# A change to a kernel

A Trainium2 kernel in Tile. Each change is traced through the code before it is run; then its result is given, and at the end why.

## The inputs

From the reference program:

~~~python
D_MODEL = 1024
BATCH = 1
SEQ = 1024
DEPTH = 1
CHUNK = 64
N_MIXERS = 2
EXPAND = 2
D_INNER = EXPAND * D_MODEL
SC_WIDTH = 3
SSD_HEAD_DIM = 64
SSD_HEADS = D_INNER // SSD_HEAD_DIM
SSD_GROUPS = 8
SSD_HPG = SSD_HEADS // SSD_GROUPS
SSD_STATE = 128
SSD_CONV = 4
SSD_XBC = D_INNER + 2 * SSD_GROUPS * SSD_STATE
SSD_IN = D_INNER + SSD_XBC + SSD_HEADS
N_SC_LAYERS = (DEPTH + N_MIXERS - 1) // N_MIXERS
N_SSD_LAYERS = DEPTH // N_MIXERS
EPS = 1e-6
kernel_name = "hybrid_shortconv_ssd_sandwich"
_drawn_inputs = setup_inputs
def setup_inputs(seed: int = 0) -> dict:
    key = jax.random.key(seed)
    ks = jax.random.split(key, 16)
    f32 = jnp.float32
    x = jax.random.normal(ks[0], (BATCH, SEQ, D_MODEL), f32)
    pre_norm = 1.0 + 0.02 * jax.random.normal(ks[1], (DEPTH, D_MODEL), f32)
    post_norm = 1.0 + 0.02 * jax.random.normal(ks[2], (DEPTH, D_MODEL), f32)
    sc_w_in = jax.random.normal(ks[3], (N_SC_LAYERS, D_MODEL, 4 * D_INNER), f32) * D_MODEL ** -0.5
    sc_conv_w = jax.random.normal(ks[4], (N_SC_LAYERS, SC_WIDTH, D_INNER), f32) * SC_WIDTH ** -0.5
    sc_w_out = jax.random.normal(ks[5], (N_SC_LAYERS, D_INNER, D_MODEL), f32) * D_INNER ** -0.5
    ssd_w_in = jax.random.normal(ks[6], (N_SSD_LAYERS, D_MODEL, SSD_IN), f32) * D_MODEL ** -0.5
    ssd_conv_w = jax.random.normal(ks[7], (N_SSD_LAYERS, SSD_CONV, SSD_XBC), f32) * SSD_CONV ** -0.5
    ssd_conv_b = 0.01 * jax.random.normal(ks[8], (N_SSD_LAYERS, SSD_XBC), f32)
    dt0 = jnp.exp(jax.random.uniform(ks[9], (N_SSD_LAYERS, SSD_HEADS), f32,
                                     math.log(1e-3), math.log(1e-1)))
    ssd_dt_bias = dt0 + jnp.log(-jnp.expm1(-dt0))
    ssd_a_log = jnp.log(jax.random.uniform(ks[10], (N_SSD_LAYERS, SSD_HEADS), f32, 1.0, 16.0))
    ssd_d_skip = 1.0 + 0.1 * jax.random.normal(ks[11], (N_SSD_LAYERS, SSD_HEADS), f32)
    ssd_norm = 1.0 + 0.02 * jax.random.normal(ks[12], (N_SSD_LAYERS, D_INNER), f32)
    ssd_w_out = jax.random.normal(ks[13], (N_SSD_LAYERS, D_INNER, D_MODEL), f32) * D_INNER ** -0.5
    return {"x": x, "pre_norm": pre_norm, "post_norm": post_norm,
            "sc_w_in": sc_w_in, "sc_conv_w": sc_conv_w, "sc_w_out": sc_w_out,
            "ssd_w_in": ssd_w_in, "ssd_conv_w": ssd_conv_w, "ssd_conv_b": ssd_conv_b,
            "ssd_dt_bias": ssd_dt_bias, "ssd_a_log": ssd_a_log, "ssd_d_skip": ssd_d_skip,
            "ssd_norm": ssd_norm, "ssd_w_out": ssd_w_out}
def setup_inputs(seed=0):
    import zlib
    import numpy as np
    out = dict(_drawn_inputs(seed))
    spreads = {}
    factors = {}
    for name, (base, spread) in spreads.items():
        noise = np.random.default_rng([zlib.crc32(name.encode()), seed]).standard_normal(out[name].shape)
        drawn = base * np.exp(spread * noise) if base else spread * noise
        out[name] = __import__('jax').numpy.asarray(drawn.astype(out[name].dtype))
    for name, factor in factors.items():
        out[name] = (out[name] * factor).astype(out[name].dtype)
    return out
~~~

## The kernel

This version passes the check below.

~~~python
from contextlib import ExitStack
import concourse.bass as bass
import concourse.tile as tile
from concourse import mybir
from concourse.masks import make_identity
from concourse._compat import with_exitstack
F32 = mybir.dt.float32
F32R = mybir.dt.float32r
BF16 = mybir.dt.bfloat16
AF = mybir.ActivationFunctionType
ALU = mybir.AluOpType
EPS = 1e-6
WARM = 20
@with_exitstack
def kernel_body(
    ctx: ExitStack,
    tc: tile.TileContext,
    x: bass.AP,
    pre_norm: bass.AP,
    post_norm: bass.AP,
    w_in: bass.AP,
    conv_w: bass.AP,
    w_out: bass.AP,
    out: bass.AP,
):
    nc = tc.nc
    P = 128
    _, L, D = x.shape
    CI = w_out.shape[1]
    NT = L // P
    NK = D // P
    NC = CI // P
    HB = 512
    NE = D // HB
    TAPS = conv_w.shape[1]
    KH = NK // 2
    TH = NT // 2
    Z, BG, CG, V = 0, 1, 2, 3
    assert L == 2 * HB and D == 2 * HB and NK == NT == 8
    xf = x.rearrange("b l d -> (b l) d")
    of = out.rearrange("b l d -> (b l) d")
    wiv = w_in[0].rearrange("(k p) n -> p k n", p=P)
    wov = w_out[0].rearrange("(c p) n -> p c n", p=P)
    const = ctx.enter_context(tc.tile_pool(name="const", bufs=1))
    small = ctx.enter_context(tc.tile_pool(name="small", bufs=2))
    up = ctx.enter_context(tc.tile_pool(name="up", bufs=7))
    wp = ctx.enter_context(tc.tile_pool(name="wp", bufs=3))
    raw = ctx.enter_context(tc.tile_pool(name="raw", bufs=3))
    psum = ctx.enter_context(tc.tile_pool(name="psum", bufs=8, space=bass.MemoryType.PSUM))
    dram = ctx.enter_context(tc.tile_pool(name="dram", bufs=1, space=bass.MemoryType.DRAM))
    ctx.enter_context(tc.manual_schedule())
    def bank(name):
        return psum.tile([P, HB], F32, tag="bank", name=name)
    def flat(t):
        return t.rearrange("p a b -> p (a b)")
    ident = const.tile([P, P], F32, tag="ident", name="ident")
    eps_t = const.tile([P, 1], F32, tag="eps_t", name="eps_t")
    cw = const.tile([P, TAPS * NC], F32, tag="cw", name="cw")
    y_d = dram.tile([P, NC, L], F32, tag="y_d", name="y_d")
    def rstd_start(ss, name, n=1):
        sd = small.tile([P, n], F32, tag=f"sd{n}", name=f"sd_{name}")
        nc.scalar.activation(sd, ss, AF.Sqrt, bias=eps_t)
        return sd, ss, name, n
    def rstd_finish(started):
        sd, ss, name, n = started
        def col(tag):
            return small.tile([P, n], F32, tag=f"{tag}{n}", name=f"{tag}_{name}")
        ve, r0, r2, nt, hr, rs = (col(tag) for tag in ("ve", "r0", "r2", "nt", "hr", "rs"))
        nc.vector.tensor_scalar(ve, ss, EPS, None, op0=ALU.add)
        nc.vector.reciprocal(r0, sd)
        nc.vector.tensor_mul(r2, r0, r0)
        nc.vector.tensor_scalar(hr, r0, -0.5, None, op0=ALU.mult)
        nc.vector.tensor_mul(nt, r2, ve)
        nc.vector.scalar_tensor_tensor(rs, nt, 3.0, hr, op0=ALU.subtract, op1=ALU.mult)
        return rs
    PAIRS = [(c, tys) for c in range(NC) for tys in ((CG, V), (Z, BG))]
    raws, sums, wt = {}, {}, {}
    def fetch(p, rows=(0, 1)):
        if p >= len(PAIRS):
            return
        c, tys = PAIRS[p]
        if p not in raws:
            raws[p] = raw.tile([P, 2, NK, P], F32, tag="raw", name=f"raw_{p}")
        for n in rows:
            c0 = tys[n] * CI + c * P
            nc.sync.dma_start(raws[p][:, n], wiv[:, :, c0 : c0 + P])
    def add_s(p, part):
        if p >= len(PAIRS):
            return
        r = raws[p]
        a11, a12, a21, a22 = (flat(r[:, n, k * KH : (k + 1) * KH]) for n in (0, 1) for k in (0, 1))
        if part == 0:
            sums[p] = raw.tile([P, 4, HB], F32, tag="sum", name=f"sum_{p}", bufs=1)
        s = sums[p]
        if part == 0:
            nc.gpsimd.tensor_add(s[:, 1], a21, a22)
            nc.gpsimd.tensor_sub(s[:, 0], s[:, 1], a11)
        else:
            nc.gpsimd.tensor_sub(s[:, 2], a11, a21)
            nc.gpsimd.tensor_sub(s[:, 3], a12, s[:, 0])
    def split(src, hi, lo):
        nc.scalar.copy(hi, src)
        nc.vector.tensor_sub(lo, src, hi.bitcast(F32))
    def split_w(p, part):
        if p >= len(PAIRS):
            return
        n = 2 * HB if part < 3 else HB
        tag = "w8" if part < 3 else "w4"
        t = wp.tile([P, 2, n], F32R, tag=tag, name=f"w{part}_{p}", bufs=3 if part < 3 else 2)
        if part == 0:
            src = flat(raws[p][:, 0])
        elif part == 3:
            src = flat(raws[p][:, 1, KH:])
        else:
            src = flat(sums[p][:, 2 * (part - 1) : 2 * part])
        split(src, t[:, 0], t[:, 1])
        wt[p, part] = t
    WHERE = {"a": (0, 0), "b": (0, HB), "c": (1, 0), "e": (1, HB), "d": (2, 0), "f": (2, HB), "g": (3, 0)}
    ORDER = "abcedfg"
    UH, UL = {}, {}
    def new_u(i):
        u = up.tile([P, 2, KH, HB], F32R, tag="u", name=f"u_{i}")
        UH[i], UL[i] = u[:, 0], u[:, 1]
    for i in ORDER[:-1]:
        new_u(i)
    banks = {}
    def product(p, i, ks=None):
        part, off = WHERE[i]
        w = wt[p, part]
        which = {"b": "y", "e": "v", "f": "v"}.get(i, "x")
        first = i in "abe"
        if first and (p, which) not in banks:
            banks[p, which] = bank(f"p{which}_{p}")
        ps = banks[p, which]
        for k in range(KH) if ks is None else ks:
            hi = w[:, 0, off + k * P : off + (k + 1) * P]
            lo = w[:, 1, off + k * P : off + (k + 1) * P]
            last = k == KH - 1
            nc.tensor.matmul(ps, lo, UH[i][:, k], start=first and k == 0, stop=False, skip_group_check=True)
            nc.tensor.matmul(ps, hi, UL[i][:, k], start=False, stop=False, skip_group_check=True)
            nc.tensor.matmul(ps, hi, UH[i][:, k], start=False, stop=last, skip_group_check=True)
    sn, cvs = {}, {}
    def snap(p, i):
        t = snp.tile([P, HB], F32, tag="sn", name=f"sn{i}_{p}", bufs=5)
        nc.scalar.copy(t, banks[p, "v" if i == "e" else "x"])
        sn[p, i] = t
    def tap(c, j):
        i = j * NC + c
        return cw[:, i : i + 1]
    def after(p, i):
        c = p // 2
        x_, v_ = banks[p, "x"], banks.get((p, "v"))
        if i in "ace":
            snap(p, i)
        if i == "b":
            t = sn[p, "a"]
            nc.vector.tensor_add(t, banks[p, "y"], t)
            if p % 2:
                nc.scalar.activation(t, t, AF.Silu)
        elif i == "d":
            t = sn[p, "e"]
            nc.vector.tensor_add(t, x_, t)
            if p % 2:
                nc.gpsimd.tensor_mul(t, t, cvs[c][:, HB:])
        elif i == "f":
            t = sn[p, "c"]
            nc.vector.tensor_add(t, v_, t)
            if p % 2:
                nc.scalar.activation(t, t, AF.Silu)
                nc.gpsimd.tensor_mul(cvs[c][:, HB:], t, sn[p, "e"])
            else:
                nc.gpsimd.tensor_mul(gpad[:, TAPS - 1 + HB :], t, sn[p, "e"])
        elif i == "g":
            if p % 2:
                cv = cvs[c][:, :HB]
                nc.vector.tensor_mul(cv, x_, cv)
                nc.vector.tensor_mul(cv, cv, sn[p, "a"])
                nc.sync.dma_start(y_d[:, c], cvs.pop(c))
            else:
                nc.vector.tensor_mul(gpad[:, TAPS - 1 : TAPS - 1 + HB], x_, sn[p, "a"])
                conv(c)
    idle = small.tile([P, P], F32, tag="idle", name="idle", bufs=1)
    nc.vector.memset(idle, 0.0)
    nc.gpsimd.memset(eps_t, EPS)
    make_identity(nc, ident)
    warm = small.tile([P, 1], F32, tag="sd1", name="warm")
    nc.scalar.activation(warm, eps_t, AF.Sqrt)
    mixed = ExitStack()
    snp = mixed.enter_context(tc.tile_pool(name="snp", bufs=1, reuse_waits="tile"))
    head = ExitStack()
    hp = head.enter_context(tc.tile_pool(name="head", bufs=1, reuse_waits="tile"))
    xa = hp.tile([P, TH, D], F32, tag="xa", name="xa")
    xb = up.tile([P, TH, D], F32, tag="u", name="xb")
    xs = [xa[:, t] for t in range(TH)] + [xb[:, t] for t in range(TH)]
    rows = wp.tile([P, 2, P], F32, tag="w4", name="rows", bufs=2)
    grow, cw_rows = rows[:NK, 0], rows[: TAPS * NC, 1]
    junk = wp.tile([P, D], F32, tag="w4", name="junk", bufs=2)
    sq = small.tile([P, NT], F32, tag="sq", name="sq", bufs=1)
    gcol = small.tile([P, NK], F32, tag="gcol", name="gcol", bufs=1)
    def load_x(t):
        nc.sync.dma_start(xs[t], xf[t * P : (t + 1) * P, :])
    load_x(0)
    nc.sync.dma_start(grow, pre_norm.rearrange("a (k p) -> (a k) p", p=P))
    for t in range(1, TH):
        load_x(t)
    fetch(0)
    for t in range(TH, NT):
        load_x(t)
    nc.sync.dma_start(cw_rows, conv_w[0].rearrange("t (c p) -> (t c) p", p=P))
    fetch(1)
    fetch(2)
    pw = bank("pw")
    for _ in range(WARM):
        nc.tensor.matmul(pw[:, :P], idle, idle, start=True, stop=True)
    pg = bank("pg")
    nc.tensor.transpose(pg[:, :NK], grow, ident[:NK, :NK])
    nc.vector.tensor_copy(gcol, pg[:, :NK])
    def square(t):
        nc.scalar.activation(junk, xs[t], AF.Square, scale=D ** -0.5, accum_out=sq[:, t : t + 1])
    def root(ts):
        return rstd_start(sq[:, ts[0] : ts[-1] + 1], f"pre{ts[0]}", len(ts))
    def col(half, k):
        return half[:, :, k * P : (k + 1) * P]
    def by_tile(a):
        return a.rearrange("p (t l) -> p t l", t=TH)
    pk = {}
    def high(i, kk, src, scale):
        nc.scalar.activation(UH[i][:, kk], src, AF.Copy, scale=scale)
    def low(i, kk, src, scale):
        nc.vector.scalar_tensor_tensor(
            UL[i][:, kk], src, scale, UH[i][:, kk].bitcast(F32), op0=ALU.mult, op1=ALU.subtract
        )
    def keep(k, scalar):
        g = gcol[:, k : k + 1]
        if scalar:
            nc.scalar.activation(col(xa, k), by_tile(pk[k]), AF.Copy, scale=g)
        else:
            nc.vector.tensor_scalar(col(xa, k), by_tile(pk[k]), g, None, op0=ALU.mult)
    def turn(k, t):
        if k not in pk:
            pk[k] = bank(f"pk_{k}")
        nc.tensor.transpose(pk[k][:, t * P : (t + 1) * P], xs[t][:, k * P : (k + 1) * P], ident)
    plain_w = {}
    def split_plain(p, n):
        if (p, n) == (1, 1):
            t = raw.tile([P, 2, D], F32R, tag="sum", name=f"wn{n}_{p}", bufs=1)
        else:
            t = wp.tile([P, 2, D], F32R, tag="w8", name=f"wn{n}_{p}", bufs=3)
        split(flat(raws[p][:, n]), t[:, 0], t[:, 1])
        plain_w[p, n] = t
    def plain(p, n, half, part):
        i = "abef"[2 * half + part]
        if (p, n, half) not in banks:
            banks[p, n, half] = bank(f"pp_{p}_{n}_{half}")
        ps, w = banks[p, n, half], plain_w[p, n]
        for kk in range(KH):
            k = part * KH + kk
            hi, lo = (w[:, h, k * P : (k + 1) * P] for h in (0, 1))
            nc.tensor.matmul(ps, lo, UH[i][:, kk], start=part == 0 and kk == 0, stop=False, skip_group_check=True)
            nc.tensor.matmul(ps, hi, UL[i][:, kk], start=False, stop=False, skip_group_check=True)
            nc.tensor.matmul(ps, hi, UH[i][:, kk], start=False, stop=kk == KH - 1, skip_group_check=True)
    def plain_snap(p, n):
        t = snp.tile([P, HB], F32, tag="sn", name=f"sp{n}_{p}", bufs=5)
        nc.scalar.copy(t, banks[p, n, 0])
        sn[p, n] = t
    def plain_add(p, n):
        nc.vector.tensor_add(sn[p, n], banks[p, n, 1], sn[p, n])
    for t in range(TH):
        square(t)
        rs = rstd_finish(root([t]))
        nc.vector.tensor_scalar(xs[t], xs[t], rs, None, op0=ALU.mult)
        for k in range(NK - 1):
            turn(k, t)
    split_plain(0, 0)
    def high_k(k):
        high("ab"[k // KH], k % KH, pk[k], gcol[:, k : k + 1])
    def low_k(k):
        low("ab"[k // KH], k % KH, pk[k], gcol[:, k : k + 1])
    high_k(0)
    low_k(0)
    keep(0, True)
    for k in (1, 2, 3):
        high_k(k)
        low_k(k)
        if k == 2:
            keep(1, False)
    split_plain(0, 1)
    plain(0, 0, 0, 0)
    for t in range(TH):
        turn(NK - 1, t)
    plain(0, 1, 0, 0)
    square(TH)
    for k in range(KH, NK):
        high_k(k)
        low_k(k)
        if k == 4:
            keep(2, False)
        if k == 5:
            square(TH + 1)
            keep(3, False)
        if k == 6:
            keep(4, True)
            keep(5, False)
        if k == 7:
            square(TH + 2)
            keep(6, True)
            keep(7, False)
    plain_snap(0, 0)
    plain_snap(0, 1)
    plain(0, 0, 0, 1)
    plain(0, 1, 0, 1)
    square(TH + 3)
    started = root(list(range(TH, NT)))
    rs = rstd_finish(started)
    dg = small.tile([P, TH, P], F32, tag="dg", name="dg", bufs=1)
    for t in range(TH):
        nc.vector.tensor_scalar(dg[:, t], ident, rs[:, t : t + 1], None, op0=ALU.mult)
    for n in (0, 1):
        split_plain(1, n)
    def turn2(kk):
        both = []
        for k in (kk, kk + KH):
            pt = bank(f"pt_{k}")
            for t in range(TH):
                nc.tensor.matmul(
                    pt[:, t * P : (t + 1) * P], xb[:, t, k * P : (k + 1) * P], dg[:, t], start=True, stop=True,
                    skip_group_check=True,
                )
            both.append(pt)
        return both
    def second(kk, p12, p22):
        t1, t2, b11 = col(xb, kk), col(xb, kk + KH), col(xa, kk)
        g1, g2 = gcol[:, kk : kk + 1], gcol[:, kk + KH : kk + KH + 1]
        nc.vector.scalar_tensor_tensor(t1, by_tile(p12), g1, b11, op0=ALU.mult, op1=ALU.subtract)
        high("f", kk, p22, g2)
        nc.vector.scalar_tensor_tensor(t2, by_tile(p22), g2, t1, op0=ALU.mult, op1=ALU.subtract)
        nc.scalar.copy(by_tile(UH["e"][:, kk]), t1)
        low("f", kk, p22, g2)
        nc.vector.tensor_sub(by_tile(UL["e"][:, kk]), t1, by_tile(UH["e"][:, kk]).bitcast(F32))
    for kk, (n, part) in enumerate(((0, 0), (1, 0), (0, 1), (1, 1))):
        plain(1, n, 0, part)
        ptk = turn2(kk)
        if part == 0:
            plain_snap(1, n)
        second(kk, *ptk)
    def cols4(half, q, j):
        ks = slice((q * KH + 2 * j) * P, (q * KH + 2 * j + 2) * P)
        return half[:, :, ks].rearrange("p t (k l) -> p k t l", k=2)
    def t_split(i, half, q):
        for j in range(2):
            hi, lo = (u[i][:, 2 * j : 2 * j + 2].rearrange("p k (t l) -> p k t l", t=TH) for u in (UH, UL))
            src = cols4(half, q, j)
            nc.scalar.copy(hi, src)
            nc.vector.tensor_sub(lo, src, hi.bitcast(F32))
    def t_sub(q):
        for j in range(2):
            b, t2 = cols4(xa, q, j), cols4(xb, 1, j)
            if q == 0:
                nc.gpsimd.tensor_sub(b, t2, b)
            else:
                nc.gpsimd.tensor_sub(b, b, t2)
    for n in (0, 1):
        for part in (0, 1):
            plain(1, n, 1, part)
    t_sub(0)
    t_split("c", xb, 1)
    t_sub(1)
    t_split("d", xa, 0)
    new_u("g")
    t_split("g", xa, 1)
    plain_add(1, 0)
    plain_add(1, 1)
    pc = bank("pcw")
    nc.tensor.transpose(pc[:, : TAPS * NC], cw_rows, ident[: TAPS * NC, : TAPS * NC])
    nc.scalar.copy(cw, pc[:, : TAPS * NC])
    head.close()
    tmp = mixed.enter_context(tc.tile_pool(name="tmp", bufs=1, reuse_waits="tile"))
    gpad = tmp.tile([P, TAPS - 1 + L], F32, tag="gpad", name="gpad")
    nc.vector.memset(gpad[:, : TAPS - 1], 0.0)
    fetch(3)
    fetch(4)
    add_s(2, 0)
    split_w(2, 0)
    for n in (0, 1):
        for part in (0, 1):
            plain(0, n, 1, part)
    add_s(2, 1)
    split_w(2, 3)
    plain_add(0, 0)
    plain_add(0, 1)
    def conv(c):
        cv = tmp.tile([P, L], F32, tag="cv", name=f"cv_{c}", bufs=2)
        nc.scalar.activation(cv, gpad[:, :L], AF.Copy, scale=tap(c, 0))
        for j in range(1, TAPS):
            nc.vector.scalar_tensor_tensor(
                cv, gpad[:, j : j + L], tap(c, j), cv, op0=ALU.mult, op1=ALU.add
            )
        cvs[c] = cv
    cg0 = snp.tile([P, HB], F32, tag="sn", name="cg0", bufs=5)
    nc.scalar.copy(cg0, banks[0, 0, 0])
    nc.vector.tensor_mul(gpad[:, TAPS - 1 : TAPS - 1 + HB], banks[0, 1, 0], cg0)
    nc.vector.tensor_mul(gpad[:, TAPS - 1 + HB :], sn[0, 0], sn[0, 1])
    split_w(2, 1)
    conv(0)
    z0 = snp.tile([P, HB], F32, tag="sn", name="z0", bufs=5)
    nc.scalar.activation(z0, banks[1, 0, 0], AF.Silu)
    nc.scalar.activation(sn[1, 0], sn[1, 0], AF.Silu)
    nc.vector.tensor_mul(cvs[0][:, :HB], banks[1, 1, 0], cvs[0][:, :HB])
    nc.vector.tensor_mul(cvs[0][:, :HB], cvs[0][:, :HB], z0)
    nc.vector.tensor_mul(cvs[0][:, HB:], cvs[0][:, HB:], sn[1, 1])
    nc.vector.tensor_mul(cvs[0][:, HB:], cvs[0][:, HB:], sn[1, 0])
    nc.sync.dma_start(y_d[:, 0], cvs.pop(0))
    split_w(2, 2)
    wos, yts, wraws, yraws = {}, {}, {}, {}
    most, last = slice(0, NC - 1), slice(NC - 1, NC)
    def split_wo(j):
        r = wraws.pop(j)
        if j < 6:
            t = up.tile([P, 2, 2, D], F32R, tag="u", name=f"wo_{j}")
            ts = [t[:, 0], t[:, 1]]
        else:
            ts = []
            for n in range(2):
                pool, tag = (wp, "w8") if 2 * j + n == 12 else (p2, "wo")
                ts.append(pool.tile([P, 2, D], F32R, tag=tag, name=f"wo_{j}_{n}", bufs=3))
        for n in range(2):
            split(r[:, n], ts[n][:, 0], ts[n][:, 1])
            wos[2 * j + n] = ts[n]
    def fetch_wo(j):
        wraws[j] = raw.tile([P, 2, D], F32, tag="raw", name=f"wor_{j}")
        nc.sync.dma_start(wraws[j], wov[:, 2 * j : 2 * j + 2])
    def fetch_y(t, cs):
        if t not in yraws:
            tag, n = ("raw", 3) if t == 0 else ("sum", 1)
            yraws[t] = raw.tile([P, NC, P], F32, tag=tag, name=f"yr_{t}", bufs=n)
        nc.sync.dma_start(yraws[t][:, cs], y_d[:, cs, t * P : (t + 1) * P])
    def split_y(t, cs):
        if t not in yts:
            if t % 3 == 0:
                u = up.tile([P, 2, NC, P], F32R, tag="u", name=f"y_{t}")
                yts[t] = u[:, 0], u[:, 1]
            else:
                pool, tag = ((wp, "w8"), (raw, "raw"))[t % 3 - 1]
                yts[t] = [pool.tile([P, NC, P], F32R, tag=tag, name=f"y{h}_{t}", bufs=3) for h in "hl"]
        hi, lo = yts[t]
        split(yraws[t][:, cs], hi[:, cs], lo[:, cs])
    END = len(PAIRS) - 1
    for p in range(2, len(PAIRS)):
        for i in ORDER:
            product(p, i)
            after(p, i)
            q = p + 1
            if i == "a" and p < END:
                add_s(q, 0)
                if p + 3 <= END:
                    fetch(p + 3)
                elif p == END - 2:
                    fetch_wo(0)
            if p == END:
                if i == "a":
                    fetch_wo(1)
                    fetch_y(1, most)
                elif i == "b":
                    split_y(0, most)
                elif i == "c":
                    split_wo(0)
                    fetch_wo(2)
                elif i == "e":
                    split_wo(1)
                    fetch_wo(3)
                elif i == "d":
                    split_y(1, most)
                elif i == "f":
                    split_wo(2)
                    fetch_wo(4)
            elif i == "b":
                split_w(q, 0)
                add_s(q, 1)
            elif i == "e":
                split_w(q, 1)
                if p == END - 1:
                    fetch_y(0, most)
            elif i == "f":
                split_w(q, 2)
            elif i == "g":
                split_w(q, 3)
    mixed.close()
    p2 = ctx.enter_context(tc.tile_pool(name="p2", bufs=1, reuse_waits="tile"))
    gpost = wp.tile([P, D], F32, tag="w4", name="gpost", bufs=2)
    nc.sync.dma_start(gpost, post_norm.broadcast_to([P, D]))
    for t in (0, 1):
        fetch_y(t, last)
    split_wo(3)
    fetch_wo(5)
    split_wo(4)
    fetch_wo(6)
    for t in (0, 1):
        split_y(t, last)
    fetch_wo(7)
    for j in range(5, NC // 2):
        split_wo(j)
    xr = raw.tile([P, 2, D], F32, tag="raw", name="xr")
    ot = wp.tile([P, NE, HB], F32, tag="w4", name="ot", bufs=2)
    pss = {}
    every = slice(0, NC)
    def out_banks(t):
        pss[t] = [bank(f"po_{t}_{e}") for e in range(NE)]
    def out_mm(t, c):
        hi, lo = yts[t]
        wo = wos[c]
        for e, ps in enumerate(pss[t]):
            es = slice(e * HB, (e + 1) * HB)
            nc.tensor.matmul(ps, lo[:, c], wo[:, 0, es], start=c == 0, stop=False)
            nc.tensor.matmul(ps, hi[:, c], wo[:, 1, es], start=False, stop=False)
            nc.tensor.matmul(ps, hi[:, c], wo[:, 0, es], start=False, stop=c == NC - 1)
    def load_res(t):
        nc.sync.dma_start(xr[:, t % 2], xf[t * P : (t + 1) * P, :])
    def finish(t):
        so = small.tile([P, NE], F32, tag="so", name=f"so_{t}")
        for e, ps in enumerate(pss[t]):
            jk = p2.tile([P, HB], BF16, tag="jk", name=f"jk_{t}_{e}")
            nc.scalar.activation(jk, ps, AF.Square, scale=D ** -0.5, accum_out=so[:, e : e + 1])
        ss = small.tile([P, 1], F32, tag="ss", name=f"ss_{t}")
        nc.vector.tensor_add(ss, so[:, 0:1], so[:, 1:2])
        rs = rstd_finish(rstd_start(ss, f"post{t}"))
        for e, ps in enumerate(pss[t]):
            es = slice(e * HB, (e + 1) * HB)
            r = xr[:, t % 2, es]
            nc.vector.scalar_tensor_tensor(ot[:, e], ps, rs, gpost[:, es], op0=ALU.mult, op1=ALU.mult)
            if t < NT - 1:
                nc.gpsimd.tensor_add(r, ot[:, e], r)
            else:
                nc.vector.tensor_add(r, ot[:, e], r)
            nc.sync.dma_start(of[t * P : (t + 1) * P, es], r)
    load_res(0)
    load_res(1)
    fetch_y(2, every)
    split_y(2, every)
    fetch_y(3, every)
    out_banks(0)
    out_banks(1)
    for c in range(NC):
        for t in (0, 1):
            out_mm(t, c)
    for t in (0, 1):
        finish(t)
    for t in range(2, NT):
        load_res(t)
        out_banks(t)
        for c in range(NC):
            out_mm(t, c)
        if t + 1 < NT:
            split_y(t + 1, every)
            if t + 2 < NT:
                fetch_y(t + 2, every)
        finish(t)
_INS = ["x", "pre_norm", "post_norm", "sc_w_in", "sc_conv_w", "sc_w_out"]
def kernel(**inputs):
    import numpy as np
    import concourse.bacc as bacc
    from concourse.bass_utils import run_bass_kernel_spmd
    nc = bacc.Bacc("TRN2", target_bir_lowering=False, num_devices=1)
    arrays, args = {}, []
    for name in _INS:
        a = np.ascontiguousarray(inputs[name])
        arrays[f"in_{name}"] = a
        args.append(
            nc.dram_tensor(f"in_{name}", a.shape, mybir.dt.from_np(a.dtype), kind="ExternalInput").ap()
        )
    shape = arrays["in_x"].shape
    args.append(nc.dram_tensor("out_0", shape, F32, kind="ExternalOutput").ap())
    with tile.TileContext(nc) as tc:
        kernel_body(tc, *args)
    r = run_bass_kernel_spmd(nc, [arrays], core_ids=[0])
    return r.results[0]["out_0"]
~~~

## The check

Each version is built for the chip and then run in the instruction-level simulator with its race detector on. The run must end, and the outputs must be finite and agree with the reference within bounds. A version can fail by a data race, a semaphore race, a deadlock, NaN or inf, wrong values, a read of memory that it has not written, or a refusal by the build. The simulator fills memory that was never written with NaN and refuses most reads of bytes that still belong to an earlier tile. Tile gives a tile its slot at its first write; tiles of one tag take their slots in the order in which the code first writes them, while other ready work may be reordered; a deadlock over slots is found when the kernel is built.

## Change 1, to the kernel above

~~~diff
--- before.py
+++ after.py
@@ -10,7 +10,7 @@
 AF = mybir.ActivationFunctionType
 ALU = mybir.AluOpType
 EPS = 1e-6
-WARM = 20
+WARM = 14
 @with_exitstack
 def kernel_body(
     ctx: ExitStack,
@@ -190,13 +190,15 @@
     head = ExitStack()
     hp = head.enter_context(tc.tile_pool(name="head", bufs=1, reuse_waits="tile"))
     xa = hp.tile([P, TH, D], F32, tag="xa", name="xa")
+    bt = flat(xa).rearrange("p (q k l) -> p q k l", q=2, k=KH)
     xb = up.tile([P, TH, D], F32, tag="u", name="xb")
     xs = [xa[:, t] for t in range(TH)] + [xb[:, t] for t in range(TH)]
-    rows = wp.tile([P, 2, P], F32, tag="w4", name="rows", bufs=2)
+    rows = wp.tile([P, 2 + TH, P], F32, tag="w4", name="rows", bufs=2)
     grow, cw_rows = rows[:NK, 0], rows[: TAPS * NC, 1]
     junk = wp.tile([P, D], F32, tag="w4", name="junk", bufs=2)
     sq = small.tile([P, NT], F32, tag="sq", name="sq", bufs=1)
     gcol = small.tile([P, NK], F32, tag="gcol", name="gcol", bufs=1)
+    dg = [rows[:, 2:], small.tile([P, TH, P], F32, tag="dg", name="dg", bufs=1)]
     def load_x(t):
         nc.sync.dma_start(xs[t], xf[t * P : (t + 1) * P, :])
     load_x(0)
@@ -206,48 +208,54 @@
     fetch(0)
     for t in range(TH, NT):
         load_x(t)
+    fetch(1)
     nc.sync.dma_start(cw_rows, conv_w[0].rearrange("t (c p) -> (t c) p", p=P))
-    fetch(1)
     fetch(2)
     pw = bank("pw")
-    for _ in range(WARM):
-        nc.tensor.matmul(pw[:, :P], idle, idle, start=True, stop=True)
-    pg = bank("pg")
-    nc.tensor.transpose(pg[:, :NK], grow, ident[:NK, :NK])
-    nc.vector.tensor_copy(gcol, pg[:, :NK])
+    def stir(n):
+        for _ in range(n):
+            nc.tensor.matmul(pw[:, :P], idle, idle, start=True, stop=True, skip_group_check=True)
     def square(t):
         nc.scalar.activation(junk, xs[t], AF.Square, scale=D ** -0.5, accum_out=sq[:, t : t + 1])
-    def root(ts):
-        return rstd_start(sq[:, ts[0] : ts[-1] + 1], f"pre{ts[0]}", len(ts))
-    def col(half, k):
-        return half[:, :, k * P : (k + 1) * P]
+    def square_v(t):
+        nc.vector.scalar_tensor_tensor(
+            flat(UL["e"][:, :2]), xs[t], 1.0 / D, xs[t], op0=ALU.mult, op1=ALU.mult, accum_out=sq[:, t : t + 1]
+        )
+    def diag(ts):
+        rs = rstd_finish(rstd_start(sq[:, ts[0] : ts[-1] + 1], f"pre{ts[0]}", len(ts)))
+        for j, t in enumerate(ts):
+            nc.vector.tensor_scalar(dg[t // TH][:, t % TH], ident, rs[:, j : j + 1], None, op0=ALU.mult)
+    pk = {}
+    def turn(k, t):
+        if (k, t // TH) not in pk:
+            pk[k, t // TH] = bank(f"pk_{k}_{t // TH}")
+        q = t % TH
+        nc.tensor.matmul(
+            pk[k, t // TH][:, q * P : (q + 1) * P], xs[t][:, k * P : (k + 1) * P], dg[t // TH][:, q],
+            start=True, stop=True, skip_group_check=True,
+        )
+    def col(k):
+        return xb[:, :, k * P : (k + 1) * P]
     def by_tile(a):
         return a.rearrange("p (t l) -> p t l", t=TH)
-    pk = {}
-    def high(i, kk, src, scale):
-        nc.scalar.activation(UH[i][:, kk], src, AF.Copy, scale=scale)
-    def low(i, kk, src, scale):
+    def high(i, kk, src, k):
+        nc.scalar.activation(UH[i][:, kk], src, AF.Copy, scale=gcol[:, k : k + 1])
+    def low(i, kk, src, k):
         nc.vector.scalar_tensor_tensor(
-            UL[i][:, kk], src, scale, UH[i][:, kk].bitcast(F32), op0=ALU.mult, op1=ALU.subtract
+            UL[i][:, kk], src, gcol[:, k : k + 1], UH[i][:, kk].bitcast(F32), op0=ALU.mult, op1=ALU.subtract
         )
-    def keep(k, scalar):
-        g = gcol[:, k : k + 1]
-        if scalar:
-            nc.scalar.activation(col(xa, k), by_tile(pk[k]), AF.Copy, scale=g)
+    plain_w = {}
+    def tile_plain(p, n):
+        if (p, n) == (1, 1):
+            plain_w[p, n] = raw.tile([P, 2, D], F32R, tag="sum", name=f"wn{n}_{p}", bufs=1)
         else:
-            nc.vector.tensor_scalar(col(xa, k), by_tile(pk[k]), g, None, op0=ALU.mult)
-    def turn(k, t):
-        if k not in pk:
-            pk[k] = bank(f"pk_{k}")
-        nc.tensor.transpose(pk[k][:, t * P : (t + 1) * P], xs[t][:, k * P : (k + 1) * P], ident)
-    plain_w = {}
-    def split_plain(p, n):
-        if (p, n) == (1, 1):
-            t = raw.tile([P, 2, D], F32R, tag="sum", name=f"wn{n}_{p}", bufs=1)
-        else:
-            t = wp.tile([P, 2, D], F32R, tag="w8", name=f"wn{n}_{p}", bufs=3)
-        split(flat(raws[p][:, n]), t[:, 0], t[:, 1])
-        plain_w[p, n] = t
+            plain_w[p, n] = wp.tile([P, 2, D], F32R, tag="w8", name=f"wn{n}_{p}", bufs=3)
+    def high_plain(p, n):
+        tile_plain(p, n)
+        nc.scalar.copy(plain_w[p, n][:, 0], flat(raws[p][:, n]))
+    def low_plain(p, n):
+        t = plain_w[p, n]
+        nc.vector.tensor_sub(t[:, 1], flat(raws[p][:, n]), t[:, 0].bitcast(F32))
     def plain(p, n, half, part):
         i = "abef"[2 * half + part]
         if (p, n, half) not in banks:
@@ -256,120 +264,115 @@
         for kk in range(KH):
             k = part * KH + kk
             hi, lo = (w[:, h, k * P : (k + 1) * P] for h in (0, 1))
-            nc.tensor.matmul(ps, lo, UH[i][:, kk], start=part == 0 and kk == 0, stop=False, skip_group_check=True)
+            nc.tensor.matmul(ps, hi, UH[i][:, kk], start=part == 0 and kk == 0, stop=False, skip_group_check=True)
             nc.tensor.matmul(ps, hi, UL[i][:, kk], start=False, stop=False, skip_group_check=True)
-            nc.tensor.matmul(ps, hi, UH[i][:, kk], start=False, stop=kk == KH - 1, skip_group_check=True)
+            nc.tensor.matmul(ps, lo, UH[i][:, kk], start=False, stop=kk == KH - 1, skip_group_check=True)
     def plain_snap(p, n):
         t = snp.tile([P, HB], F32, tag="sn", name=f"sp{n}_{p}", bufs=5)
         nc.scalar.copy(t, banks[p, n, 0])
         sn[p, n] = t
     def plain_add(p, n):
         nc.vector.tensor_add(sn[p, n], banks[p, n, 1], sn[p, n])
+    def rebuild(q):
+        for j in range(2):
+            ks = slice(2 * j, 2 * j + 2)
+            i = "ab"[q]
+            nc.vector.tensor_add(bt[:, q, ks], UH[i][:, ks].bitcast(F32), UL[i][:, ks].bitcast(F32))
+    stir(WARM)
     for t in range(TH):
         square(t)
-        rs = rstd_finish(root([t]))
-        nc.vector.tensor_scalar(xs[t], xs[t], rs, None, op0=ALU.mult)
+        diag([t])
         for k in range(NK - 1):
             turn(k, t)
-    split_plain(0, 0)
-    def high_k(k):
-        high("ab"[k // KH], k % KH, pk[k], gcol[:, k : k + 1])
-    def low_k(k):
-        low("ab"[k // KH], k % KH, pk[k], gcol[:, k : k + 1])
-    high_k(0)
-    low_k(0)
-    keep(0, True)
+        if t == 0:
+            pg = pw[:, P : P + NK]
+            nc.tensor.transpose(pg, grow, ident[:NK, :NK])
+            nc.vector.tensor_copy(gcol, pg)
+        stir(6)
+    high_plain(0, 0)
+    def read_k(k):
+        i, kk = "ab"[k // KH], k % KH
+        high(i, kk, pk[k, 0], k)
+        low(i, kk, pk[k, 0], k)
+    read_k(0)
+    low_plain(0, 0)
     for k in (1, 2, 3):
-        high_k(k)
-        low_k(k)
-        if k == 2:
-            keep(1, False)
-    split_plain(0, 1)
+        read_k(k)
+    high_plain(0, 1)
+    low_plain(0, 1)
     plain(0, 0, 0, 0)
     for t in range(TH):
         turn(NK - 1, t)
+    read_k(4)
+    plain_snap(0, 0)
     plain(0, 1, 0, 0)
-    square(TH)
-    for k in range(KH, NK):
-        high_k(k)
-        low_k(k)
-        if k == 4:
-            keep(2, False)
-        if k == 5:
-            square(TH + 1)
-            keep(3, False)
-        if k == 6:
-            keep(4, True)
-            keep(5, False)
-        if k == 7:
-            square(TH + 2)
-            keep(6, True)
-            keep(7, False)
-    plain_snap(0, 0)
+    for k in (5, 6, 7):
+        read_k(k)
     plain_snap(0, 1)
     plain(0, 0, 0, 1)
     plain(0, 1, 0, 1)
-    square(TH + 3)
-    started = root(list(range(TH, NT)))
-    rs = rstd_finish(started)
-    dg = small.tile([P, TH, P], F32, tag="dg", name="dg", bufs=1)
-    for t in range(TH):
-        nc.vector.tensor_scalar(dg[:, t], ident, rs[:, t : t + 1], None, op0=ALU.mult)
+    square(TH)
+    square_v(TH + 1)
+    square(TH + 2)
+    square_v(TH + 3)
+    diag(list(range(TH, NT)))
     for n in (0, 1):
-        split_plain(1, n)
+        high_plain(1, n)
+        low_plain(1, n)
+    rebuild(0)
     def turn2(kk):
-        both = []
         for k in (kk, kk + KH):
-            pt = bank(f"pt_{k}")
-            for t in range(TH):
-                nc.tensor.matmul(
-                    pt[:, t * P : (t + 1) * P], xb[:, t, k * P : (k + 1) * P], dg[:, t], start=True, stop=True,
-                    skip_group_check=True,
-                )
-            both.append(pt)
-        return both
-    def second(kk, p12, p22):
-        t1, t2, b11 = col(xb, kk), col(xb, kk + KH), col(xa, kk)
+            for t in range(TH, NT):
+                turn(k, t)
+    def second(kk):
+        t1, t2 = col(kk), col(kk + KH)
+        p12, p22 = pk[kk, 1], pk[kk + KH, 1]
         g1, g2 = gcol[:, kk : kk + 1], gcol[:, kk + KH : kk + KH + 1]
-        nc.vector.scalar_tensor_tensor(t1, by_tile(p12), g1, b11, op0=ALU.mult, op1=ALU.subtract)
-        high("f", kk, p22, g2)
+        nc.vector.scalar_tensor_tensor(t1, by_tile(p12), g1, by_tile(bt[:, 0, kk]), op0=ALU.mult, op1=ALU.subtract)
+        high("f", kk, p22, kk + KH)
         nc.vector.scalar_tensor_tensor(t2, by_tile(p22), g2, t1, op0=ALU.mult, op1=ALU.subtract)
         nc.scalar.copy(by_tile(UH["e"][:, kk]), t1)
-        low("f", kk, p22, g2)
+        low("f", kk, p22, kk + KH)
         nc.vector.tensor_sub(by_tile(UL["e"][:, kk]), t1, by_tile(UH["e"][:, kk]).bitcast(F32))
+    turn2(0)
     for kk, (n, part) in enumerate(((0, 0), (1, 0), (0, 1), (1, 1))):
+        second(kk)
         plain(1, n, 0, part)
-        ptk = turn2(kk)
+        if kk + 1 < KH:
+            turn2(kk + 1)
         if part == 0:
             plain_snap(1, n)
-        second(kk, *ptk)
-    def cols4(half, q, j):
+    def cols4(q, j):
         ks = slice((q * KH + 2 * j) * P, (q * KH + 2 * j + 2) * P)
-        return half[:, :, ks].rearrange("p t (k l) -> p k t l", k=2)
-    def t_split(i, half, q):
+        return xb[:, :, ks].rearrange("p t (k l) -> p k t l", k=2)
+    def halves(a, j):
+        return a[:, 2 * j : 2 * j + 2].rearrange("p k (t l) -> p k t l", t=TH)
+    def t_split(i, src):
         for j in range(2):
-            hi, lo = (u[i][:, 2 * j : 2 * j + 2].rearrange("p k (t l) -> p k t l", t=TH) for u in (UH, UL))
-            src = cols4(half, q, j)
-            nc.scalar.copy(hi, src)
-            nc.vector.tensor_sub(lo, src, hi.bitcast(F32))
+            hi, lo = (halves(u[i], j) for u in (UH, UL))
+            nc.scalar.copy(hi, src(j))
+            nc.vector.tensor_sub(lo, src(j), hi.bitcast(F32))
     def t_sub(q):
         for j in range(2):
-            b, t2 = cols4(xa, q, j), cols4(xb, 1, j)
+            b, t2 = halves(bt[:, q], j), cols4(1, j)
             if q == 0:
-                nc.gpsimd.tensor_sub(b, t2, b)
+                nc.vector.tensor_sub(b, t2, b)
             else:
-                nc.gpsimd.tensor_sub(b, b, t2)
+                nc.vector.tensor_sub(b, b, t2)
     for n in (0, 1):
         for part in (0, 1):
             plain(1, n, 1, part)
+    t_split("c", lambda j: cols4(1, j))
     t_sub(0)
-    t_split("c", xb, 1)
+    t_split("d", lambda j: halves(bt[:, 0], j))
+    plain_add(1, 0)
+    rebuild(1)
+    plain_add(1, 1)
     t_sub(1)
-    t_split("d", xa, 0)
     new_u("g")
-    t_split("g", xa, 1)
-    plain_add(1, 0)
-    plain_add(1, 1)
+    add_s(2, 0)
+    split_w(2, 0)
+    t_split("g", lambda j: halves(bt[:, 1], j))
     pc = bank("pcw")
     nc.tensor.transpose(pc[:, : TAPS * NC], cw_rows, ident[: TAPS * NC, : TAPS * NC])
     nc.scalar.copy(cw, pc[:, : TAPS * NC])
@@ -379,13 +382,13 @@
     nc.vector.memset(gpad[:, : TAPS - 1], 0.0)
     fetch(3)
     fetch(4)
-    add_s(2, 0)
-    split_w(2, 0)
     for n in (0, 1):
         for part in (0, 1):
             plain(0, n, 1, part)
     add_s(2, 1)
     split_w(2, 3)
+    split_w(2, 1)
+    split_w(2, 2)
     plain_add(0, 0)
     plain_add(0, 1)
     def conv(c):
@@ -396,21 +399,23 @@
                 cv, gpad[:, j : j + L], tap(c, j), cv, op0=ALU.mult, op1=ALU.add
             )
         cvs[c] = cv
-    cg0 = snp.tile([P, HB], F32, tag="sn", name="cg0", bufs=5)
-    nc.scalar.copy(cg0, banks[0, 0, 0])
-    nc.vector.tensor_mul(gpad[:, TAPS - 1 : TAPS - 1 + HB], banks[0, 1, 0], cg0)
-    nc.vector.tensor_mul(gpad[:, TAPS - 1 + HB :], sn[0, 0], sn[0, 1])
-    split_w(2, 1)
-    conv(0)
-    z0 = snp.tile([P, HB], F32, tag="sn", name="z0", bufs=5)
-    nc.scalar.activation(z0, banks[1, 0, 0], AF.Silu)
-    nc.scalar.activation(sn[1, 0], sn[1, 0], AF.Silu)
-    nc.vector.tensor_mul(cvs[0][:, :HB], banks[1, 1, 0], cvs[0][:, :HB])
-    nc.vector.tensor_mul(cvs[0][:, :HB], cvs[0][:, :HB], z0)
-    nc.vector.tensor_mul(cvs[0][:, HB:], cvs[0][:, HB:], sn[1, 1])
-    nc.vector.tensor_mul(cvs[0][:, HB:], cvs[0][:, HB:], sn[1, 0])
-    nc.sync.dma_start(y_d[:, 0], cvs.pop(0))
-    split_w(2, 2)
+    def first_chunk(i):
+        if i == "b":
+            g = gpad[:, TAPS - 1 : TAPS - 1 + HB]
+            nc.scalar.copy(g, banks[0, 0, 0])
+            nc.vector.tensor_mul(g, banks[0, 1, 0], g)
+            nc.vector.tensor_mul(gpad[:, TAPS - 1 + HB :], sn[0, 0], sn[0, 1])
+        elif i == "c":
+            conv(0)
+        elif i == "e":
+            cv, z = cvs.pop(0), banks[1, 0, 0]
+            nc.scalar.activation(z, z, AF.Silu)
+            nc.scalar.activation(sn[1, 0], sn[1, 0], AF.Silu)
+            nc.vector.tensor_mul(cv[:, :HB], banks[1, 1, 0], cv[:, :HB])
+            nc.vector.tensor_mul(cv[:, :HB], z, cv[:, :HB])
+            nc.gpsimd.tensor_mul(cv[:, HB:], cv[:, HB:], sn[1, 1])
+            nc.gpsimd.tensor_mul(cv[:, HB:], cv[:, HB:], sn[1, 0])
+            nc.sync.dma_start(y_d[:, 0], cv)
     wos, yts, wraws, yraws = {}, {}, {}, {}
     most, last = slice(0, NC - 1), slice(NC - 1, NC)
     def split_wo(j):
@@ -449,6 +454,8 @@
         for i in ORDER:
             product(p, i)
             after(p, i)
+            if p == 2:
+                first_chunk(i)
             q = p + 1
             if i == "a" and p < END:
                 add_s(q, 0)
~~~

### Trace

1. The diff, hunk by hunk.
- `WARM` goes from 20 to 14.
- `bt` views `xa` as [P, 2, 4, 512]; `rows` grows to [P, 6, P] in tag "w4"; `dg` becomes a pair, `rows[:, 2:]` and the old small tile.
- `fetch(1)` moves before the `cw_rows` load.
- `pg` moves into `pw[:, P:P+NK]`; `stir` is added. `turn` becomes a matmul against a diagonal; `square_v` is new and `keep` goes.
- The plain weight split is cut into `high_plain` and `low_plain`; the order inside `plain` changes; `rebuild` is new.
- The first-half loop, `turn2`, `second` and `t_sub` are rewritten; `bt` replaces the old `xa` columns.
- `add_s(2, 0)` and `split_w(2, 0)` move up; `split_w(2, 1)` and `(2, 2)` move up to behind `split_w(2, 3)`.
- The first chunk's tail becomes `first_chunk(i)`, called inside p == 2; `cg0` and `z0` go.

2. Space. `rows` is 6*128*4 = 3072 bytes, and `junk` in the same tag is 4096, so the "w4" slot keeps its size. `dg` in `small` existed before. No other allocation grows.

3. Can the w4 tag jam? Its two slots hold `rows` and `junk`. The next tile is `w3_2`, written by `split_w(2, 3)`. `junk` ends at `square(TH + 2)`, and `rows` ends at the `cw_rows` transpose into `pc`. Both come earlier in the code, so slots are available.

4. Who writes each `dg`? `diag([t])` for t = 0..3 writes `dg[0][:, t]`, which is row 2+t of `rows`, on all 128 partitions, before `turn(k, t)`. `diag([4..7])` writes `dg[1][:, 0..3]` with `rs[:, 0..3]`. `grow` and `cw_rows` occupy rows 0 and 1, so nothing overlaps.

5. Value of `turn`: the stationary operand is `xs[t][:, kP:(k+1)P]` and the moving one `ident*rs`. The Trainium skill's TensorE page gives `lhsT.T @ rhs`, so the result is the transposed block with each token scaled by its rstd. That replaces scaling `xs` in place and then transposing. Each call starts with `start=True` on 128 columns of a bank. The PSUM page says that clears bits, not data, over the bank, and no column is accumulated, so the earlier quarters survive.

6. Bank count, first half: `pw`, then `pk_0_0`..`pk_6_0`, is exactly 8. The ninth first write is `pp_0_0_0`. `pw` is finished by then: its last `stir(6)` at t = 3 precedes it on TensorE, and the gcol copy was at t = 0. `pk_0_0`..`pk_3_0` are read by `read_k(0..3)` before it as well. `pk_7_0` and `pp_0_1_0` follow into freed slots. Do `read_k` calls wait on anything later on TensorE? `read_k(0..6)` need only `turn`s already issued, and `read_k(7)` needs `turn(7, t)`, issued before `plain(0, 1, 0, 0)`. No cycle appears.

7. `pg` shares `pw`'s bank with `stir`. VectorE copies `pg` while the next `stir(6)` writes columns 0..127. These are different columns of one bank, which the skill's PSUM page counts as a collision if simultaneous. Tile serialises same-bank pairs of two engines inside one tile, so the stir waits for the copy. The copy waits only for the transpose, so no cycle forms. `gcol` is written before its first reader, `read_k(0)`.

8. Bank count, second half. Long holders: `pp_0_0_0`, `pp_0_1_0`, then `pp_1_0_0`, `pp_1_1_0`. At kk = 0: two old holders, `pk_0_1`, `pk_4_1`, then `pp_1_0_0`, then `pk_1_1`, `pk_5_1`: at most 7 before releases. At kk = 3: four holders plus two. The half-1 tiles `(1, n, 1)` make six, and after `plain_add(1, n)` they free. `pcw` and `(0, n, 1)` fit.

9. Does holding four banks into p = 2 block? `product(2, "a")` takes x, "b" takes y, "e" takes v: 7 at most. `first_chunk("b")` frees two and `first_chunk("e")` the other two. Before p = 3 all four are gone.

10. Tag "sn" has 5 slots. `sn[0,0]`, `sn[0,1]`, `sn[1,0]`, `sn[1,1]` hold four; `snap(2, "a")` takes the fifth. `first_chunk("b")` reads the (0, n) pair last, so `snap(2, "c")` and `snap(2, "e")` take their slots. `first_chunk("e")` then frees the last pair before `snap(3, "a")`. The releasing VectorE multiply waits on nothing later than product b. Closed, with no slot to spare.

11. `gpad` is shared by c = 0 and c = 1. `first_chunk("b")` writes it and `conv(0)` reads it at "c". `after(2, "f")` writes the second half for c = 1 and "g" the first half. ORDER is a, b, c, e, d, f, g, so the reads precede those writes, and Tile tracks the WAR. `cv_0` and `cv_1` use both "cv" slots; `cv_0` leaves by DMA at "e".

12. Legal operands in `first_chunk`: `activation(z, z, Silu)` reads and writes an fp32 PSUM bank, which ScalarE may do. Both VectorE multiplies have one PSUM input each. The two GpSimd multiplies touch only `cv` and `sn`, both SBUF. `z` is read after its write, through Tile's dependency.

13. `bt` over `xa`: `rebuild(0)` overwrites elements 0..2047, that is x tiles 0 and 1. Their last readers are `turn(7, 0)` and `turn(7, 1)`, issued earlier and tracked. `rebuild(1)` overwrites tiles 2 and 3 likewise. `UH["a"]+UL["a"]` restores the gained, normalised block to about fp32 precision. Shapes are [P, 2, 512] on both sides.

14. `second(0)`: t1 = b12*g - `bt[:, 0, 0]`, viewed [P, 4, 128], matching `col(0)` of `xb`. It writes columns 0 and 4 of `xb`, already read by `turn2(0)`; `turn2(1)` reads columns 1 and 5. At kk = 3 the columns are 3 and 7. `t_sub(0)` gives t2 - b11 and `t_sub(1)` gives b21 - t2, as before. "c" splits t2 unaltered. `halves` and `cols4` both give p, k, t, l.

15. `square_v` writes scratch to `UL["e"][:, :2]`, [P, 1024] once flattened, matching `xs[t]`. `u_e` has a slot: six u tiles plus `xb` are 7. `second` overwrites all of `UL["e"]` before `plain(1, n, 1, 0)` reads it. (x/D)*x summed is the mean square, equal to `square`'s scale. Does `accum_out` on this op sum? The Trainium skill says an accumulator-output form is two VectorE instructions but not the reduction this form uses; the sum is the natural reading. `sq` is fp32; only the scratch output is F32R.

16. `new_u("g")` takes `xb`'s slot: `t_sub(1)` is `xb`'s last reader and precedes `t_split("g")`. `bt` is last read there, before `head.close()`; the pool's `reuse_waits="tile"` covers `gpad` over `xa`.

17. Weights: `sum_2` takes the slot of `plain_w[1,1]`, last read by `plain(1, 1, 1, 1)`, above `add_s(2, 0)`. `w0_2` takes `plain_w[1,0]`'s slot. `w1_2` and `w2_2` take those of `plain_w[0, n]` after `plain(0, n, 1, part)`. `add_s(2, 1)` fills `sums[2:4]` before `split_w(2, 2)`. `add_s(3, 0)` finds `sum_2` finished.

18. `plain` order: the opening `start` moves to the hi*UH matmul, still the first in its bank; the snap is taken after part 0 and before part 1. Values are unchanged.

19. No fault was found on any schedule. The riskiest new access is the `sn` and bank reuse in p = 2, closed by `first_chunk("b")` running before `snap(2, "c")`. What remains open is `accum_out` on `scalar_tensor_tensor`, possible as a build refusal or wrong sum. The forecast is a pass.

Verdict before the run: it passes the check (chance of passing: 86 in 100).

### Result

The version passed the check. It also gave the right result on a Trainium2 chip.

## Why change 1 passed

A near version deadlocked:

~~~text
DeadlockException: Deadlock detected!
Tile cg0_687 (needed by I-688, InstTensorCopy from kernel.py::405) is waiting for a slot of tag 'sn' of pool 'snp' (bufs=5); all of that tag's slots are held by sna_2_665, sp0_0_302, sp0_1_418, sp1_0_323, sp1_1_449.
If the tiles on a line above must be live at the same time, raise bufs= for their tag or give some of them another tag.
  line 580, in kernel: with tile.TileContext(nc) as tc:
~~~

From that version to this one:

~~~diff
--- before.py
+++ after.py
@@ -402,17 +402,16 @@
     def first_chunk(i):
         if i == "b":
-            cg0 = snp.tile([P, HB], F32, tag="sn", name="cg0", bufs=5)
-            nc.scalar.copy(cg0, banks[0, 0, 0])
-            nc.vector.tensor_mul(gpad[:, TAPS - 1 : TAPS - 1 + HB], banks[0, 1, 0], cg0)
+            g = gpad[:, TAPS - 1 : TAPS - 1 + HB]
+            nc.scalar.copy(g, banks[0, 0, 0])
+            nc.vector.tensor_mul(g, banks[0, 1, 0], g)
             nc.vector.tensor_mul(gpad[:, TAPS - 1 + HB :], sn[0, 0], sn[0, 1])
         elif i == "c":
             conv(0)
         elif i == "e":
-            z0 = snp.tile([P, HB], F32, tag="sn", name="z0", bufs=5)
-            nc.scalar.activation(z0, banks[1, 0, 0], AF.Silu)
+            cv, z = cvs.pop(0), banks[1, 0, 0]
+            nc.scalar.activation(z, z, AF.Silu)
             nc.scalar.activation(sn[1, 0], sn[1, 0], AF.Silu)
-            cv = cvs.pop(0)
             nc.vector.tensor_mul(cv[:, :HB], banks[1, 1, 0], cv[:, :HB])
-            nc.vector.tensor_mul(cv[:, :HB], cv[:, :HB], z0)
+            nc.vector.tensor_mul(cv[:, :HB], z, cv[:, :HB])
             nc.gpsimd.tensor_mul(cv[:, HB:], cv[:, HB:], sn[1, 1])
             nc.gpsimd.tensor_mul(cv[:, HB:], cv[:, HB:], sn[1, 0])
~~~

The tightest place is tag "sn" of pool "snp", which has `bufs=5`. When p = 2 begins, `sn[0, 0]`, `sn[0, 1]`, `sn[1, 0]` and `sn[1, 1]` are live, and `snap(2, "a")` takes the fifth slot. A sixth "sn" tile first written before any of those is last read can never get a slot if each of those last reads depends on it, or stands on its engine behind work that needs it. The message shows that rule at work.

In the near version `cg0` was that sixth tile. The message lists the holders as `sna_2`, `sp0_0`, `sp0_1`, `sp1_0` and `sp1_1`. `sp0_0` and `sp1_0` are last read by `nc.vector.tensor_mul(gpad[:, TAPS - 1 + HB :], sn[0, 0], sn[0, 1])`, which stands after the write of `cg0`. The other three are read later still.

Here `nc.scalar.copy(g, banks[0, 0, 0])` puts that value straight into `gpad`, so the multiply runs and releases two slots. `first_chunk("b")` precedes `after(2, "c")`, so the "c" and "e" snaps take those two and the tag is full again.

A `z0` in "sn" would then likely have waited as well (not run). `nc.scalar.activation(z, z, AF.Silu)` stays in its PSUM bank. The Trainium skill's PSUM page lets ScalarE read PSUM and write 4-byte dtypes there, and each VectorE multiply has at most one PSUM input.

The trace in hindsight. The forecast was right. Step 10 decided it: its count of four live tiles plus `snap(2, "a")` is the list of holders in the near version's message. One false count: step 12's "Both VectorE multiplies have one PSUM input each". `first_chunk` holds four VectorE multiplies, three of them with one PSUM input (`banks[0, 1, 0]`, `banks[1, 1, 0]`, `z`) and one with none; its legality finding still holds. The doubt in step 15 about `accum_out` on `scalar_tensor_tensor` was a reading, not a stated rule. The passing check and the right result on the chip settle that the build accepts it and that the values come out within bounds. Step 9's seven banks stand as an upper bound.

To carry over. When work on old tiles is moved into a loop that first writes tiles of the same tag, count the live tiles at each first write, and check that any further tile comes only after a last read that frees a slot.
